# Decode attention: value pages loaded ahead into eight buffers, with later key loads moved to the sync queue

A Trainium2 kernel in raw Bass, reviewed for correctness before it was run.

## The reference

~~~python
import math
import jax, jax.numpy as jnp
from jax import lax
import numpy as np
D_MODEL = 1024
BATCH = 1
SEQ = 512
DEPTH = 1
DEC_BATCH = 8
DEC_SEQ = 1
PAST_LEN = 1024
PAGE_SIZE = 128
N_HEADS = 8
HEAD_DIM = 64
N_KV_HEADS = 2
ATT_WIDTH = N_HEADS * HEAD_DIM
IDX_HEADS = 8
IDX_DIM = 64
TOPK_MAX = 256
Q_BLOCK = 128
N_BUCKETS = 32
MAX_EXACT = N_BUCKETS // 2
MAX_DISTANCE = 128
HG_HEADS = 4
HG_DK = 128
HG_DV = 128
HG_KEY_WIDTH = HG_HEADS * HG_DK
HG_VAL_WIDTH = HG_HEADS * HG_DV
HG_CHUNK = 64
PEER_HEADS = 8
PEER_NKEYS = 128
PEER_EXPERTS = PEER_NKEYS * PEER_NKEYS
PEER_DQ = 256
PEER_TOPK = 16
PEER_BLOCK = 256
PLE_DIM = 256
EPS = 1e-6
IN_SPLITS = (ATT_WIDTH, N_KV_HEADS * HEAD_DIM, N_KV_HEADS * HEAD_DIM,
             IDX_HEADS * IDX_DIM, IDX_DIM, IDX_HEADS,
             HG_KEY_WIDTH, HG_KEY_WIDTH, HG_VAL_WIDTH, HG_VAL_WIDTH,
             D_MODEL, D_MODEL)
IN_WIDTH = sum(IN_SPLITS)
kernel_name = 'dsa_hgrn2_peer_hybrid_step'
def rmsnorm(x, g):
    xf = x.astype(jnp.float32)
    y = xf * lax.rsqrt(jnp.mean(xf * xf, axis=-1, keepdims=True) + EPS)
    return (y * g.astype(jnp.float32)).astype(x.dtype)
def rel_bucket(dist):
    n = jnp.maximum(dist, 0)
    nf = jnp.maximum(n, 1).astype(jnp.float32)
    large = MAX_EXACT + (jnp.log(nf / MAX_EXACT) / math.log(MAX_DISTANCE / MAX_EXACT)
                         * (N_BUCKETS - MAX_EXACT)).astype(jnp.int32)
    large = jnp.minimum(large, N_BUCKETS - 1)
    return jnp.where(n < MAX_EXACT, n, large)
rows_gather = jax.vmap(lambda a, i: a[i])
def index_topk(qi, wi, ki, qpos, topk):
    s = jnp.einsum('bqhd,bld->bqhl', qi.astype(jnp.float32), ki.astype(jnp.float32)) * IDX_DIM ** -0.5
    score = jnp.einsum('bqh,bqhl->bql', wi.astype(jnp.float32), jax.nn.relu(s))
    causal = jnp.arange(ki.shape[1], dtype=jnp.int32)[None, :] <= qpos[:, None]
    score = jnp.where(causal[None], score, -jnp.inf)
    _, idx = lax.top_k(score, topk)
    valid = idx <= qpos[None, :, None]
    return idx, valid
def sparse_attend(q, kg, vg, idx, valid, qpos, rel_bias):
    B, Q = q.shape[:2]
    G = N_HEADS // N_KV_HEADS
    qg = q.reshape(B, Q, N_KV_HEADS, G, HEAD_DIM).astype(jnp.float32)
    logits = jnp.einsum('bqcgd,bqncd->bqcgn', qg, kg.astype(jnp.float32)) * HEAD_DIM ** -0.5
    bucket = rel_bucket(qpos[None, :, None] - idx)
    bias = rel_bias.astype(jnp.float32)[bucket]
    bias = bias.reshape(B, Q, -1, N_KV_HEADS, G).transpose(0, 1, 3, 4, 2)
    logits = jnp.where(valid[:, :, None, None, :], logits + bias, -jnp.inf)
    p = jax.nn.softmax(logits, axis=-1)
    o = jnp.einsum('bqcgn,bqncd->bqcgd', p, vg.astype(jnp.float32))
    return o.reshape(B, Q, ATT_WIDTH).astype(q.dtype)
def attn_prompt(q, k, v, qi, ki, wi, rel_bias):
    B, T = q.shape[:2]
    topk = min(TOPK_MAX, T // 4)
    nb = T // Q_BLOCK
    def blk(a):
        return a.reshape((B, nb, Q_BLOCK) + a.shape[2:]).swapaxes(0, 1)
    qpos = jnp.arange(T, dtype=jnp.int32).reshape(nb, Q_BLOCK)
    def one(args):
        qb, qib, wib, pos = args
        idx, valid = index_topk(qib, wib, ki, pos, topk)
        kg = rows_gather(k, idx)
        vg = rows_gather(v, idx)
        return sparse_attend(qb, kg, vg, idx, valid, pos, rel_bias)
    out = lax.map(one, (blk(q), blk(qi), blk(wi), qpos))
    return out.swapaxes(0, 1).reshape(B, T, ATT_WIDTH)
def attn_sample(q, k_new, v_new, qi, ki_new, wi, cache_k, cache_v, cache_kidx, page_table, rel_bias):
    DB, T = q.shape[:2]
    past = page_table.shape[1] * PAGE_SIZE
    topk = min(TOPK_MAX, (past + T) // 4)
    ki_past = cache_kidx[page_table].reshape(DB, past, IDX_DIM)
    ki_all = jnp.concatenate([ki_past.astype(ki_new.dtype), ki_new], axis=1)
    qpos = past + jnp.arange(T, dtype=jnp.int32)
    idx, valid = index_topk(qi, wi, ki_all, qpos, topk)
    is_past = (idx < past)[..., None, None]
    pidx = jnp.minimum(idx, past - 1)
    phys = rows_gather(page_table, pidx // PAGE_SIZE)
    off = pidx % PAGE_SIZE
    nidx = jnp.clip(idx - past, 0, T - 1)
    kg = jnp.where(is_past, cache_k[phys, off].astype(k_new.dtype), rows_gather(k_new, nidx))
    vg = jnp.where(is_past, cache_v[phys, off].astype(v_new.dtype), rows_gather(v_new, nidx))
    return sparse_attend(q, kg, vg, idx, valid, qpos, rel_bias)
def hgrn2_scan(q, k, v, logf, S0, chunk):
    B, T, H, DK = q.shape
    DV = v.shape[-1]
    n = T // chunk
    def blk(a):
        return a.reshape((B, n, chunk) + a.shape[2:]).swapaxes(0, 1)
    tri = jnp.tril(jnp.ones((chunk, chunk), dtype=bool))
    def step(S, args):
        qc, kc, vc, lf = args
        b = jnp.cumsum(lf, axis=1)
        rel = b[:, :, None] - b[:, None, :]
        decay = jnp.exp(jnp.where(tri[None, :, :, None, None], rel, -jnp.inf))
        A = jnp.einsum('bthd,btshd,bshd->bhts', qc, decay, kc)
        o = (jnp.einsum('bhts,bshv->bthv', A, vc)
             + jnp.einsum('bthd,bhdv->bthv', qc * jnp.exp(b), S))
        bl = b[:, -1]
        S = (jnp.exp(bl)[..., None] * S
             + jnp.einsum('bshd,bshv->bhdv', kc * jnp.exp(bl[:, None] - b), vc))
        return S, o
    S, o = lax.scan(step, S0, (blk(q), blk(k), blk(v), blk(logf)))
    return o.swapaxes(0, 1).reshape(B, T, H, DV), S
def hgrn2_branch(hq, hf, hi, hg, lb, g_hgrn, S0):
    B, T = hq.shape[:2]
    f32 = jnp.float32
    lbh = lb.reshape(HG_HEADS, HG_DK)
    q = hq.reshape(B, T, HG_HEADS, HG_DK).astype(f32)
    f = lbh + (1.0 - lbh) * jax.nn.sigmoid(hf.reshape(B, T, HG_HEADS, HG_DK).astype(f32))
    v = hi.reshape(B, T, HG_HEADS, HG_DV).astype(f32)
    chunk = math.gcd(T, HG_CHUNK)
    o, S = hgrn2_scan(q, 1.0 - f, v, jnp.log(f), S0, chunk)
    o = rmsnorm(o, g_hgrn).reshape(B, T, HG_VAL_WIDTH)
    return (o * jax.nn.silu(hg.astype(f32))).astype(hq.dtype), S
def peer(x, wq, subkeys, u, v):
    N = x.shape[0]
    pad = (-N) % PEER_BLOCK
    xp = jnp.pad(x, ((0, pad), (0, 0))).reshape(-1, PEER_BLOCK, D_MODEL)
    f32 = jnp.float32
    def one(xb):
        qh = (xb @ wq).reshape(PEER_BLOCK, PEER_HEADS, 2, PEER_DQ // 2).astype(f32)
        s1 = jnp.einsum('nhd,kd->nhk', qh[:, :, 0], subkeys[0].astype(f32))
        s2 = jnp.einsum('nhd,kd->nhk', qh[:, :, 1], subkeys[1].astype(f32))
        v1, i1 = lax.top_k(s1, PEER_TOPK)
        v2, i2 = lax.top_k(s2, PEER_TOPK)
        cand = (v1[..., :, None] + v2[..., None, :]).reshape(PEER_BLOCK, PEER_HEADS, PEER_TOPK * PEER_TOPK)
        sc, ci = lax.top_k(cand, PEER_TOPK)
        e = (jnp.take_along_axis(i1, ci // PEER_TOPK, axis=-1) * PEER_NKEYS
             + jnp.take_along_axis(i2, ci % PEER_TOPK, axis=-1))
        g = jax.nn.softmax(sc, axis=-1)
        ue = u[e]
        ve = v[e]
        a = jax.nn.gelu(jnp.einsum('nd,nhkd->nhk', xb, ue, preferred_element_type=f32), approximate=False)
        return jnp.einsum('nhk,nhkd->nd', (g * a).astype(x.dtype), ve).astype(x.dtype)
    return lax.map(one, xp).reshape(-1, D_MODEL)[:N]
def decoder_layer(x, p, S0, attn_fn, lb, g_mix, w_in, w_branch_a, w_branch_b, w_out, g_hgrn,
                  g_ffn, peer_wq, peer_subkeys, peer_u, peer_v, g_ple, w_ple_gate, w_ple_proj):
    B, T, _ = x.shape
    h = rmsnorm(x, g_mix)
    offs = np.cumsum(IN_SPLITS)[:-1].tolist()
    aq, ak, av, iq, ik, iw, hq, hf, hi, hg, za, zb = jnp.split(h @ w_in, offs, axis=-1)
    q = aq.reshape(B, T, N_HEADS, HEAD_DIM)
    k = ak.reshape(B, T, N_KV_HEADS, HEAD_DIM)
    v = av.reshape(B, T, N_KV_HEADS, HEAD_DIM)
    qi = iq.reshape(B, T, IDX_HEADS, IDX_DIM)
    wi = iw * IDX_HEADS ** -0.5
    att = attn_fn(q, k, v, qi, ik, wi)
    hgo, S = hgrn2_branch(hq, hf, hi, hg, lb, g_hgrn, S0)
    mix = jax.nn.sigmoid(za) * (att @ w_branch_a) + jax.nn.sigmoid(zb) * (hgo @ w_branch_b)
    x = x + mix @ w_out
    x = x + peer(rmsnorm(x, g_ffn).reshape(B * T, D_MODEL), peer_wq, peer_subkeys, peer_u, peer_v).reshape(B, T, D_MODEL)
    x = x + jax.nn.sigmoid(rmsnorm(x, g_ple) @ w_ple_gate) * (p @ w_ple_proj)
    return x, k, v, ik, S
def setup_inputs(seed: int = 0) -> dict:
    key = jax.random.key(seed)
    ks = jax.random.split(key, 32)
    f32 = jnp.float32
    n_pages = PAST_LEN // PAGE_SIZE
    n_used = DEC_BATCH * n_pages
    n_phys = n_used + max(1, n_used // 4)
    def nrm(k, shape, scale=1.0):
        return jax.random.normal(k, shape, f32) * scale
    def gain(k, shape):
        return 1.0 + 0.1 * jax.random.normal(k, shape, f32)
    page_table = jax.random.permutation(ks[0], n_phys)[:n_used].reshape(DEC_BATCH, n_pages).astype(jnp.int32)
    return {
        'x_prompt': nrm(ks[1], (BATCH, SEQ, D_MODEL)),
        'x_sample': nrm(ks[2], (DEC_BATCH, DEC_SEQ, D_MODEL)),
        'cache_k': nrm(ks[3], (DEPTH, n_phys, PAGE_SIZE, N_KV_HEADS, HEAD_DIM)),
        'cache_v': nrm(ks[4], (DEPTH, n_phys, PAGE_SIZE, N_KV_HEADS, HEAD_DIM)),
        'cache_kidx': nrm(ks[5], (DEPTH, n_phys, PAGE_SIZE, IDX_DIM)),
        'state_hgrn': nrm(ks[6], (DEPTH, DEC_BATCH, HG_HEADS, HG_DK, HG_DV), 0.5),
        'page_table': page_table,
        'p_prompt': nrm(ks[7], (DEPTH, BATCH, SEQ, PLE_DIM)),
        'p_sample': nrm(ks[8], (DEPTH, DEC_BATCH, DEC_SEQ, PLE_DIM)),
        'g_mix': gain(ks[9], (DEPTH, D_MODEL)),
        'w_in': nrm(ks[10], (DEPTH, D_MODEL, IN_WIDTH), D_MODEL ** -0.5),
        'w_branch_a': nrm(ks[11], (DEPTH, ATT_WIDTH, D_MODEL), ATT_WIDTH ** -0.5),
        'w_branch_b': nrm(ks[12], (DEPTH, HG_VAL_WIDTH, D_MODEL), HG_VAL_WIDTH ** -0.5),
        'w_out': nrm(ks[13], (DEPTH, D_MODEL, D_MODEL), D_MODEL ** -0.5),
        'g_hgrn': gain(ks[14], (DEPTH, HG_DV)),
        'lb_logits': nrm(ks[15], (DEPTH + 1, HG_KEY_WIDTH), 0.5),
        'rel_bias': nrm(ks[16], (N_BUCKETS, N_HEADS), 0.5),
        'g_ffn': gain(ks[17], (DEPTH, D_MODEL)),
        'peer_wq': nrm(ks[18], (DEPTH, D_MODEL, PEER_HEADS * PEER_DQ), D_MODEL ** -0.5),
        'peer_subkeys': nrm(ks[19], (DEPTH, 2, PEER_NKEYS, PEER_DQ // 2), (PEER_DQ // 2) ** -0.5),
        'peer_u': nrm(ks[20], (DEPTH, PEER_EXPERTS, D_MODEL), D_MODEL ** -0.5),
        'peer_v': nrm(ks[21], (DEPTH, PEER_EXPERTS, D_MODEL), PEER_HEADS ** -0.5),
        'g_ple': gain(ks[22], (DEPTH, D_MODEL)),
        'w_ple_gate': nrm(ks[23], (DEPTH, D_MODEL, D_MODEL), D_MODEL ** -0.5),
        'w_ple_proj': nrm(ks[24], (DEPTH, PLE_DIM, D_MODEL), PLE_DIM ** -0.5),
        'g_final': gain(ks[25], (D_MODEL,)),
    }
def reference(x_prompt, x_sample, cache_k, cache_v, cache_kidx, state_hgrn, page_table, p_prompt, p_sample,
              g_mix, w_in, w_branch_a, w_branch_b, w_out, g_hgrn, lb_logits, rel_bias, g_ffn,
              peer_wq, peer_subkeys, peer_u, peer_v, g_ple, w_ple_gate, w_ple_proj, g_final):
    lb_all = jnp.cumsum(jax.nn.softmax(lb_logits.astype(jnp.float32), axis=0), axis=0)
    xp, xs = x_prompt, x_sample
    kp_l, vp_l, kip_l, sp_l = [], [], [], []
    ks_l, vs_l, kis_l, ss_l = [], [], [], []
    for i in range(DEPTH):
        lw = (g_mix[i], w_in[i], w_branch_a[i], w_branch_b[i], w_out[i], g_hgrn[i], g_ffn[i],
              peer_wq[i], peer_subkeys[i], peer_u[i], peer_v[i], g_ple[i], w_ple_gate[i], w_ple_proj[i])
        attn_p = lambda q, k, v, qi, ki, wi: attn_prompt(q, k, v, qi, ki, wi, rel_bias)
        attn_s = lambda q, k, v, qi, ki, wi: attn_sample(q, k, v, qi, ki, wi, cache_k[i], cache_v[i],
                                                         cache_kidx[i], page_table, rel_bias)
        S0p = jnp.zeros((xp.shape[0], HG_HEADS, HG_DK, HG_DV), jnp.float32)
        xp, kp, vp, kip, Sp = decoder_layer(xp, p_prompt[i], S0p, attn_p, lb_all[i], *lw)
        xs, kss, vss, kis, Ss = decoder_layer(xs, p_sample[i], state_hgrn[i].astype(jnp.float32), attn_s, lb_all[i], *lw)
        kp_l.append(kp); vp_l.append(vp); kip_l.append(kip); sp_l.append(Sp.astype(state_hgrn.dtype))
        ks_l.append(kss); vs_l.append(vss); kis_l.append(kis); ss_l.append(Ss.astype(state_hgrn.dtype))
    y_prompt = rmsnorm(xp, g_final)
    y_sample = rmsnorm(xs, g_final)
    return (y_prompt, y_sample, jnp.stack(kp_l), jnp.stack(vp_l), jnp.stack(kip_l), jnp.stack(sp_l),
            jnp.stack(ks_l), jnp.stack(vs_l), jnp.stack(kis_l), jnp.stack(ss_l))
_drawn_inputs = setup_inputs
def setup_inputs(seed=0):
    import zlib
    import numpy as np
    out = dict(_drawn_inputs(seed))
    spreads = {}
    factors = {'g_ple': 3.216}
    for name, (base, spread) in spreads.items():
        noise = np.random.default_rng([zlib.crc32(name.encode()), seed]).standard_normal(out[name].shape)
        drawn = base * np.exp(spread * noise) if base else spread * noise
        out[name] = __import__('jax').numpy.asarray(drawn.astype(out[name].dtype))
    for name, factor in factors.items():
        out[name] = (out[name] * factor).astype(out[name].dtype)
    return out
~~~

## The kernel before

This version passed the check below.

Parts that the change does not touch are left out, as marked.

~~~python
from contextlib import ExitStack
import math
import numpy as np
import concourse.bass as bass
from concourse import mybir
F32 = mybir.dt.float32
U32 = mybir.dt.uint32
I32 = mybir.dt.int32
ALU = mybir.AluOpType
ACT = mybir.ActivationFunctionType
X = mybir.AxisListType.X
P = 128
D = 1024
DC = D // P
TP = 512
NT = TP // P
TS = 8
N = TP + TS
HALF = N // 2
HD = 64
NH = 8
NQ = NH * HD // P
HG = 4
CH = 32
NCH = TP // CH
PAST = 1024
PG = 128
NPG = PAST // PG
L = PAST + 1
TOPP = min(256, TP // 4)
TOPS = min(256, L // 4)
SK = TP + P
REV = PAST + P
NB = 32
PH = 8
PK = 16
SLOT = PH * PK
E1 = 128
SENT = -3.0e38
LOW = -1.0e38
OFF = -1.0e30
EPS = 1e-6
AQ, AK, IQ, HQ, HGT, HF, ZA, ZB, MT = 0, 4, 5, 9, 13, 17, 21, 29, 37
def halves(ap):
    return ap.rearrange("p (j n) -> p j n", j=2)
class Alloc:
    def __init__(self, nc, ctx):
        self.nc, self.ctx = nc, ctx
    def sb(self, name, shape, dt=F32):
        return self.ctx.enter_context(self.nc.sbuf_tensor(name, shape, dt))
    def ps(self, name, shape):
        return self.ctx.enter_context(self.nc.psum_tensor(name, shape, F32))
    def sem(self, name):
        return self.nc.alloc_semaphore(name)
class Chain:
    def __init__(self, eng, sem):
        self.eng, self.sem, self.n = eng, sem, 0
    def __call__(self, ins):
        self.n += 1
        ins.then_inc(self.sem, 1)
        self.eng.wait_ge(self.sem, self.n)
class Slots:
    def __init__(self, a, n):
# ... lines 64 to 154 left out
def project_first(nc, I, O, c, h, proj, ikT, vtok, hitok, iwtok, rev, skew, work):
    RING = 4
    NTL = HQ
    W = REV // 3
    with ExitStack() as ctx:
# ... lines 160 to 172 left out
        TT = NT + 1
        @block.sync
        def _(sp):
# ... lines 176 to 184 left out
            sp.dma_start(skew[:, :, 0:SK - 1],
                         rev[:, REV - SK + 1:REV].unsqueeze(1).to_broadcast([NH, P, SK - 1])).then_inc(s_o, 16)
            sp.wait_ge(s_ct, 2 * TT)
            sp.dma_start(O["v_p"].rearrange("(t p) n -> p t n", p=P), vtok[:, 0:NT, :]).then_inc(s_o, 16)
            sp.dma_start(O["v_s"], vtok[0:TS, NT, :]).then_inc(s_o, 16)
            sp.wait_ge(s_cp, NTL)
            sp.dma_start(O["kT"], proj[:, AK, :]).then_inc(s_o, 16)
# ... lines 192 to 230 left out
        def _(dve):
            dve.wait_ge(s_bp, 1)
            nc.vector.tensor_copy(rev[:, 0:2 * W].rearrange("h (j w) -> h j w", j=2), pt[0:NH, 0, :, 0:W])
            nc.vector.tensor_copy(rev[:, 2 * W:REV], pt[0:NH, 1, 0, 0:W]).then_inc(s_bc, 1)
            for t in range(TT):
                m = P if t < NT else TS
                dve.wait_ge(s_pt, t + 1)
                nc.vector.tensor_copy(vtok[0:m, t, :], pt[0:m, t % 2, 0, 0:P])
                nc.vector.tensor_copy(hitok[0:m, t, 0:196], pt[0:m, t % 2, 0, P:324]).then_inc(s_ct, 1)
                nc.vector.tensor_copy(hitok[0:m, t, 196:512], pt[0:m, t % 2, 1, 0:316])
# ... lines 241 to 255 left out
class HalfTiles:
    RING = 4
    def __init__(self, nc, a, c, I, h, proj, work, name, first, count):
# ... lines 259 to 262 left out
        self.made, self.copied = a.sem(name + "_product"), a.sem(name + "_copied")
    def load(self, eng, n):
        if n >= self.RING:
            eng.wait_ge(self.made, 2 * (n - self.RING) + 2)
        eng.dma_start(self.ring[:, n % self.RING], self.I["w_t"][self.first + n]).then_inc(
            self.slots.sems[n % self.RING], 16)
    def product(self, pe, i):
# ... lines 270 to 282 left out
def index_keys(nc, I, c, h, proj, ikT, iwtok, maskp, maskS, work):
    R = TS * NH
    with ExitStack() as ctx:
# ... lines 286 to 292 left out
        m8 = a.sb("ix_max8", [P, 8])
        kx = a.sb("sx_kidx", [HD, 2, NPG, PG])
        qi = a.sb("sx_iq", [HD, TS, TS, NH])
        wx = a.sb("sx_iw", [TS, TS, NH])
# ... lines 297 to 305 left out
        steps = [(t, hd) for t in range(1, NT) for hd in range(NH)]
        def load_keys(eng, b):
            if b >= 2:
                eng.wait_ge(s_px, b - 1)
            load_pages(eng, c, I["kidxT"], kx[:, b % 2], b, s_xl[b % 2])
        @block.sync
        def _(sp):
# ... lines 313 to 326 left out
        def _(pe):
            def score(n):
                t, hd = steps[n]
                S = (t + 1) * P
# ... lines 331 to 341 left out
            for b in range(TS):
                pe.wait_ge(s_xl[b % 2], 16 * NPG * (b // 2 + 1))
                q = qi[:, b, :, :].rearrange("p b h -> p (b h)")
                for s0, s1 in pieces:
# ... lines 346 to 367 left out
        def _(act):
            def relu(n):
                t, hd = steps[n]
                S = (t + 1) * P
# ... lines 372 to 395 left out
        def _(dve):
# ... lines 397 to 403 left out
            for n, (t, hd) in enumerate(steps):
                S = (t + 1) * P
# ... lines 406 to 427 left out
            link(nc.vector.max(m8[0:TS, :], pSf[0:TS, 0:L]))
            link(nc.vector.match_replace(maskS[:, :], m8[0:TS, :], pSf[0:TS, 0:L], SENT))
def load_pages(eng, c, src, dst, b, sem):
    for g in range(NPG):
        page = eng.value_load(c.small["pages"][0:1, b * NPG + g:b * NPG + g + 1], min_val=0, max_val=c.n_phys - 1)
        eng.dma_start(dst[:, g, :], src[bass.ds(page, 1), :, :].rearrange("a p n -> p (a n)")).then_inc(sem, 16)
def attend_prompt(nc, I, c, h, proj, vtok, maskp, maskS, skew, attT, work):
    with ExitStack() as ctx:
# ... lines 436 to 465 left out
        def _(pe):
            def logits(n):
                t, m, g = heads[n]
                S = (t + 1) * P
# ... lines 470 to 482 left out
            def pv(n):
# ... lines 484 to 488 left out
                for k in range(t + 1):
                    last = nc.tensor.matmul(po[:, 0, o:o + HD], pT[:, n % 2, k * P:(k + 1) * P],
                                            vtok[:, k, g * HD:g * HD + HD], start=(k == 0), stop=(k == t))
                last.then_inc(s_o, 1)
            def att(t):
# ... lines 494 to 507 left out
                if n % 8 == 7:
                    att(n // 8)
        @block.vector
        def _(dve):
            def score(n):
                t, m, g = heads[n]
                S = (t + 1) * P
                h = m + 4 * g
                u = TP - S
                dve.wait_ge(s_l, n + 1)
                if n >= 2:
                    dve.wait_ge(s_e, n - 1)
                nc.vector.scalar_tensor_tensor(out=lg[:, n % 2, 0:S], in0=pl[:, n % 2, 0:S], scalar=HD ** -0.5,
                                               in1=toep[:, h, u:TP], op0=ALU.mult, op1=ALU.add).then_inc(s_b, 1)
                dve.wait_ge(s_b, n + 1)
                nc.vector.tensor_tensor_reduce(out=lm[:, n % 2, 0:S], in0=lg[:, n % 2, 0:S],
                                               in1=maskp[:, t, 0:S], scale=1.0, scalar=-3.0e38, op0=ALU.add,
                                               op1=ALU.max, accum_out=mx[:, t, h:h + 1]).then_inc(s_m, 1)
                dve.wait_ge(s_m, n + 1)
                nc.vector.tensor_scalar(nm[:, t, h:h + 1], mx[:, t, h:h + 1], -1.0, None, ALU.mult).then_inc(s_n, 1)
            def turned(n):
                t, m, g = heads[n]
                S = (t + 1) * P
                dve.wait_ge(s_x, n + 1)
                if n >= 2:
                    dve.wait_ge(s_o, n - 1)
                nc.vector.tensor_copy(pT[:, n % 2, 0:S], px[:, n % 2, 0:S]).then_inc(s_c, 1)
            pick = Chain(dve, s_k)
            dve.wait_ge(s_i, 16)
            score(0)
            for n in range(len(heads)):
                if n + 1 < len(heads):
                    score(n + 1)
                if n < TOPS // 8 - 1:
                    pick(nc.vector.max(m8[:, :], maskS[:, :]))
                    pick(nc.vector.match_replace(maskS[:, :], m8[:, :], maskS[:, :], SENT))
                elif n == TOPS // 8 - 1:
                    pick(nc.vector.tensor_scalar(maskS[:, :], maskS[:, :], SENT, OFF, ALU.not_equal, ALU.mult))
                turned(n)
                if n % 8 == 7:
                    t = n // 8
                    dve.wait_ge(s_e, n + 1)
                    nc.vector.reciprocal(rc[:, t, :], sm[:, t, :]).then_inc(s_r, 1)
                    dve.wait_ge(s_r, t + 1)
                    dve.wait_ge(s_o, n + 1)
                    r = rc[:, t, :].rearrange("p (g m) -> p m g", g=2).unsqueeze(3).to_broadcast([P, 4, 2, HD])
                    nc.vector.tensor_tensor(at[:, 0, :].rearrange("p (m g d) -> p m g d", m=4, g=2),
                                            po[:, 0, :].rearrange("p (m g d) -> p m g d", m=4, g=2),
                                            r, ALU.mult).then_inc(s_a, 1)
                    dve.wait_ge(s_t, t + 1)
                    nc.vector.tensor_copy(attT[:, :, t * P:(t + 1) * P],
                                          pa[:, 0, :].rearrange("p (m n) -> p m n", m=4)).then_inc(s_f, 1)
        @block.scalar
        def _(act):
            for n, (t, m, g) in enumerate(heads):
                S = (t + 1) * P
                h = m + 4 * g
                act.wait_ge(s_n, n + 1)
                if n >= 2:
                    act.wait_ge(s_x, n - 1)
                nc.scalar.activation(pr[:, n % 2, 0:S], lm[:, n % 2, 0:S], ACT.Exp, bias=nm[:, t, h:h + 1],
                                     accum_out=sm[:, t, h:h + 1]).then_inc(s_e, 1)
                tiles.copy(act, n, ACT.Sigmoid)
def sample_attention(nc, I, c, proj, vtok, rev, mk, attT, dec):
    R = TS * NH
    with ExitStack() as ctx:
        a = Alloc(nc, ctx)
        kc = a.sb("sa_k", [P, 4, NPG, PG])
        vc = a.sb("sa_v", [P, 2, NPG, P])
        qa = a.sb("sa_q", [P, TS, TS, NH])
        mx = a.sb("sa_max", [R, 4])
        pr = a.sb("sa_prob", [R, L])
        pT = a.sb("sa_probT", [P, NPG, R])
        pn = a.sb("sa_new", [R, TS])
        pnT = a.sb("sa_newT", [TS, R])
        pS = a.ps("sa_ps", [P, 3, 512])
        pC = a.ps("sa_score_ps", [P, 3, 512])
        pX = a.ps("sa_turn_ps", [P, 1, 512])
        pO = a.ps("sa_out_ps", [P, 1, 512])
        s_kl = [a.sem(f"sa_k_loaded{i}") for i in range(4)]
        s_vl = [a.sem(f"sa_v_loaded{i}") for i in range(2)]
        s_z, s_q, s_pk, s_v, s_e, s_tn, s_tc, s_ov, s_nm = (a.sem("sa_" + x) for x in (
            "zeroed", "qblocks", "kprod", "dve_chain", "exp", "turned", "turn_copied", "out", "negmax"))
        block = ctx.enter_context(nc.Block())
        pSf = pS[:, :, :].rearrange("p a b -> p (a b)")
        pCf = pC[:, :, :].rearrange("p a b -> p (a b)")
        pieces = ((0, 512), (512, 1024), (1024, L))
        def load_k(eng, b):
            if b >= 4:
                eng.wait_ge(s_pk, b - 3)
            load_pages(eng, c, I["kT"], kc[:, b % 4], b, s_kl[b % 4])
        def load_v(eng, b):
            if b >= 2:
                eng.wait_ge(s_ov, b - 1)
            load_pages(eng, c, I["vC"], vc[:, b % 2], b, s_vl[b % 2])
        @block.sync
        def _(sp):
            for b in range(0, TS, 2):
                load_k(sp, b)
        @block.gpsimd
        def _(pool):
            nc.gpsimd.memset(qa[:, :, :, :], 0.0).then_inc(s_z, 1)
            for b in range(TS):
                load_v(pool, b)
        @block.scalar
        def _(act):
            for b in range(1, 4, 2):
                load_k(act, b)
            dec.exponentials(act)
            for b in range(5, TS, 2):
                load_k(act, b)
            act.wait_ge(s_nm, 1)
            nc.scalar.activation(pr[:, :], pSf[0:R, 0:L], ACT.Exp, bias=mx[:, 1:2],
                                 accum_out=mx[:, 2:3]).then_inc(s_e, 1)
        @block.vector
        def _(dve):
            link = Chain(dve, s_v)
            dve.wait_ge(s_z, 1)
            for m in range(4):
                for g in range(2):
                    h = m + 4 * g
                    d = qa[:, :, :, :].rearrange("p a b h -> p (a b h)")[HD * g:HD * g + HD, h:h + 72 * 7 + 1:72]
                    nc.vector.tensor_scalar(d, proj[HD * g:HD * g + HD, AQ + m, TP:N], HD ** -0.5, None,
                                            ALU.mult).then_inc(s_q, 1)
            dec.factors(dve)
            dve.wait_ge(s_pk, TS + 1)
            link(nc.vector.tensor_reduce(mx[:, 0:1], pSf[0:R, 0:L], X, ALU.max))
            nc.vector.tensor_scalar(mx[:, 1:2], mx[:, 0:1], -1.0, None, ALU.mult).then_inc(s_nm, 1)
            dve.wait_ge(s_e, 1)
            link(nc.vector.reciprocal(mx[:, 3:4], mx[:, 2:3]))
            link(nc.vector.tensor_scalar(pr[:, :], pr[:, :], mx[:, 3:4], None, ALU.mult))
            link(nc.vector.tensor_scalar(pn[:, :], c.selT[:, :], pr[:, PAST:L], None, ALU.mult))
            dve.wait_ge(s_tn, 1)
            nc.vector.tensor_copy(pT[:, :, :], pX[:, 0, :].rearrange("p (g r) -> p g r", r=R)).then_inc(s_tc, 1)
            dve.wait_ge(s_tn, 2)
            nc.vector.tensor_copy(pnT[:, :], pC[0:TS, 0, 0:R]).then_inc(s_tc, 1)
            dve.wait_ge(s_ov, TS)
            for m in range(4):
                for g in range(2):
                    h = m + 4 * g
                    src = pO[HD * g:HD * g + HD, 0, 0:R].rearrange("p (b h) -> p b h", h=NH)[:, :, h]
                    nc.vector.tensor_copy(attT[HD * g:HD * g + HD, m, TP:N], src).then_inc(s_tc, 1)
        @block.tensor
        def _(pe):
            pe.wait_ge(s_q, NH)
            for b in range(TS):
                pe.wait_ge(s_kl[b % 4], 16 * NPG * (b // 4 + 1))
                q = qa[:, b, :, :].rearrange("p b h -> p (b h)")
                for s0, s1 in pieces:
                    k = (kc[:, b % 4].rearrange("p g n -> p (g n)")[:, s0:s1] if s0 < PAST
                         else proj[:, AK, TP + b:TP + b + 1])
                    last = nc.tensor.matmul(pSf[0:R, s0:s1], q, k, start=(b == 0), stop=False)
                last.then_inc(s_pk, 1)
            for s0, s1 in pieces:
                nc.tensor.matmul(pSf[0:R, s0:s1], c.sel_h[:, :, :].rearrange("p a b -> p (a b)"), rev[:, s0:s1],
                                 start=False, stop=False)
                last = nc.tensor.matmul(pSf[0:R, s0:s1], c.sel_b[:, :, :].rearrange("p a b -> p (a b)"), mk[:, s0:s1],
                                        start=False, stop=True)
            last.then_inc(s_pk, 1)
            pe.wait_ge(s_v, 4)
            for g in range(NPG):
                last = nc.tensor.transpose(pX[:, 0, g * R:(g + 1) * R], pr[:, g * PG:(g + 1) * PG], c.ident[0:R, 0:R])
            last.then_inc(s_tn, 1)
            nc.tensor.transpose(pC[0:TS, 0, 0:R], pn[:, :], c.ident[0:R, 0:R]).then_inc(s_tn, 1)
            pe.wait_ge(s_tc, 2)
            nc.tensor.matmul(pO[:, 0, 0:R], vtok[0:TS, NT, :], pnT[:, :], start=True, stop=False,
                             skip_group_check=True)
            for b in range(TS):
                pe.wait_ge(s_vl[b % 2], 16 * NPG * (b // 2 + 1))
                for g in range(NPG):
                    last = nc.tensor.matmul(pO[:, 0, b * NH:(b + 1) * NH], vc[:, b % 2, g, :],
                                            pT[:, g, b * NH:(b + 1) * NH], start=False,
                                            stop=(b == TS - 1 and g == NPG - 1), skip_group_check=True)
                last.then_inc(s_ov, 1)
class Decays:
    M = CH // 2 - 1
    def __init__(self, nc, a, c, xn, proj, work):
        self.nc, self.c, self.proj = nc, c, proj
        self.kk = xn[:, 0:HG, :]
        self.ff = proj[:, HF:HF + HG, :]
        self.q1, self.k1 = proj[:, AQ:AQ + HG, 0:TP], proj[:, IQ:IQ + HG, 0:TP]
        self.lb = a.sb("hg_lb", [P, 8, HG])
        w, n = work, HG * TP
        self.bb = w[:, 0:n].rearrange("p (h n) -> p h n", h=HG)
        self.q2 = w[:, n:2 * n].rearrange("p (h n) -> p h n", h=HG)
        self.dd = w[:, 2 * n:2 * n + HG * N].rearrange("p (h n) -> p h n", h=HG)
        self.el = a.sb("hg_decay", [P, HG, NCH])
        self.be = a.sb("hg_b_end", [P, HG, NCH])
        (self.s_v, self.s_a, self.s_lb, self.s_f, self.s_b, self.s_d1, self.s_d2, self.s_w, self.s_e) = (
            a.sem("hg_" + k) for k in ("dve_chain", "act", "lbdiff", "f_made", "b_made", "mid_diff",
                                       "end_diff", "weighted", "exps"))
    def exponentials(self, act):
        nc, lb, ff, bb, dd, q1, k1, q2, el = (self.nc, self.lb, self.ff, self.bb, self.dd, self.q1, self.k1,
                                              self.q2, self.el)
        s_a, s_lb, s_f, s_d1, s_d2, s_e = self.s_a, self.s_lb, self.s_f, self.s_d1, self.s_d2, self.s_e
        act.wait_ge(s_lb, 1)
        nc.scalar.activation(lb[:, 3:5, :], lb[:, 1:3, :], ACT.Exp).then_inc(s_a, 1)
        act.wait_ge(s_f, HG)
        for h in range(HG):
            nc.scalar.activation(dd[:, h, 0:TP], ff[:, h, 0:TP], ACT.Ln).then_inc(s_a, 1)
        for h in range(HG):
            act.wait_ge(s_d1, h + 1)
            nc.scalar.activation(q1[:, h, :], dd[:, h, 0:TP], ACT.Exp).then_inc(s_e, 1)
            nc.scalar.activation(k1[:, h, :], dd[:, h, 0:TP], ACT.Exp, scale=-1.0).then_inc(s_e, 1)
            nc.scalar.activation(q2[:, h, :], bb[:, h, :], ACT.Exp).then_inc(s_e, 1)
            nc.scalar.activation(el[:, h, :], chunks(bb, h)[:, :, CH - 1], ACT.Exp).then_inc(s_e, 1)
        for h in range(HG):
            act.wait_ge(s_d2, h + 1)
            nc.scalar.activation(dd[:, h, 0:TP], bb[:, h, :], ACT.Exp, scale=-1.0).then_inc(s_e, 1)
    def factors(self, dve):
        nc, c, proj, M = self.nc, self.c, self.proj, self.M
        lb, ff, kk, bb, dd, q1, k1, q2, be = (self.lb, self.ff, self.kk, self.bb, self.dd, self.q1, self.k1,
                                              self.q2, self.be)
        s_v, s_a, s_lb, s_f, s_b = self.s_v, self.s_a, self.s_lb, self.s_f, self.s_b
        s_d1, s_d2, s_w, s_e = self.s_d1, self.s_d2, self.s_w, self.s_e
        link = Chain(dve, s_v)
        l = c.small["lbl"]
        link(nc.vector.tensor_tensor(lb[:, 0, :], l[:, 0, :], l[:, 1, :], ALU.max))
        link(nc.vector.tensor_tensor(lb[:, 1, :], l[:, 0, :], lb[:, 0, :], ALU.subtract))
        nc.vector.tensor_tensor(lb[:, 2, :], l[:, 1, :], lb[:, 0, :], ALU.subtract).then_inc(s_lb, 1)
        dve.wait_ge(s_a, 1)
        link(nc.vector.tensor_tensor(lb[:, 5, :], lb[:, 3, :], lb[:, 4, :], ALU.add))
        link(nc.vector.reciprocal(lb[:, 6, :], lb[:, 5, :]))
        link(nc.vector.tensor_tensor(lb[:, 7, :], lb[:, 3, :], lb[:, 6, :], ALU.mult))
        link(nc.vector.tensor_scalar(lb[:, 0, :], lb[:, 7, :], -1.0, 1.0, ALU.mult, ALU.add))
        for h in range(HG):
            nc.vector.tensor_scalar(ff[:, h, :], proj[:, HF + h, :], lb[:, 0, h:h + 1], lb[:, 7, h:h + 1],
                                    ALU.mult, ALU.add).then_inc(s_f, 1)
        dve.wait_ge(s_f, HG)
        for h in range(HG):
            nc.vector.tensor_scalar(kk[:, h, :], ff[:, h, :], -1.0, 1.0, ALU.mult, ALU.add).then_inc(s_f, 1)
        for h in range(HG):
            dve.wait_ge(s_a, 2 + h)
            nc.vector.tensor_tensor_scan(bb[:, h, :], c.reset[:, :], dd[:, h, 0:TP], 0.0, ALU.mult,
# ... lines 742 to 763 left out
def hgrn(nc, I, O, c, dec, proj, hitok, hgoT):
    RS = 2 * (P // CH) + 1
    with ExitStack() as ctx:
        a = Alloc(nc, ctx)
        kk, ff, dd, q1, k1, q2, el = dec.kk, dec.ff, dec.dd, dec.q1, dec.k1, dec.q2, dec.el
        k2T = dec.bb[:, :, :].rearrange("p h (t n) -> p h t n", t=NT)
        AT = a.sb("hg_scores", [P, 2, HG, P])
        st = a.sb("hg_state", [P, RS, HG, P])
        oT = hgoT
        ss = a.sb("hg_sample_state", [P, TS, HG, P])
        kv = a.sb("hg_sample_kv", [P, 2, HG, P])
        epsc = c.eps
        pA = a.ps("hg_ps_a", [P, 2, 512])
        pB = a.ps("hg_ps_b", [P, 2, 512])
        pO = a.ps("hg_ps_o", [P, 4, 512])
        s_d, s_o = a.sem("hg_loaded"), a.sem("hg_stored")
        s_x, s_xc, s_s, s_sc, s_u, s_st, s_oo, s_oc = (a.sem("hg_" + x) for x in (
# ... lines 781 to 785 left out
        with nc.Block() as block:
            @block.tensor
            def _(pe):
# ... lines 789 to 811 left out
                def out(t):
# ... lines 813 to 816 left out
                    for h in range(HG):
                        o = pO[:, t % 2, h * P:(h + 1) * P]
                        nc.tensor.matmul(o, hitok[:, t, h * P:(h + 1) * P], AT[:, t % 2, h, :],
                                         start=True, stop=False, skip_group_check=True)
# ... lines 821 to 831 left out
                for b in range(TS):
                    if b >= 2:
                        pe.wait_ge(s_vc, b - 1)
                    nc.tensor.matmul(pO[:, 2 + b % 2, :], c.pick[:, b, :], hitok[0:TS, NT, :],
                                     start=True, stop=True).then_inc(s_vb, 1)
                pe.wait_ge(s_ss, TS)
# ... lines 838 to 844 left out
            def _(dve):
# ... lines 846 to 851 left out
                for t in range(NT):
# ... lines 853 to 868 left out
                    dve.wait_ge(s_oo, t + 1)
                    nc.vector.tensor_copy(oT[:, :, t * P:(t + 1) * P], pO[:, t % 2, :].rearrange("p (h n) -> p h n", h=HG)
                                          ).then_inc(s_oc, 1)
                dve.wait_ge(s_d, 16)
                for b in range(TS):
# ... lines 874 to 876 left out
                    for h in range(HG):
                        ins = nc.vector.tensor_scalar(kv[:, b % 2, h, :], pO[:, 2 + b % 2, h * P:(h + 1) * P],
                                                      kk[:, h, TP + b:TP + b + 1], None, ALU.mult)
                    ins.then_inc(s_vc, 1)
# ... lines 881 to 899 left out
        with nc.Block() as block:
            @block.scalar
            def _(act):
                for h in range(HG):
                    nc.scalar.activation(sq[:, h, :], oT[:, h, :], ACT.Square).then_inc(s_sq, 1)
                for h in range(HG):
                    act.wait_ge(s_ms, h + 1)
                    nc.scalar.activation(halves(rt[:, h, :]), pO[:, 2 * (h % 2):2 * (h % 2) + 2, 0:HALF], ACT.Sqrt,
                                         scale=1.0 / P, bias=epsc[:, 0:1]).then_inc(s_rt, 1)
                for h in range(HG):
                    nc.scalar.activation(sg[:, h, :], proj[:, HGT + h, :], ACT.Sigmoid).then_inc(s_rt, 1)
            @block.tensor
            def _(pe):
                for h in range(HG):
# ... lines 914 to 916 left out
                    for j in range(2):
                        last = nc.tensor.matmul(pO[:, 2 * (h % 2) + j, 0:HALF], c.ones[:, :],
                                                sq[:, h, j * HALF:(j + 1) * HALF], start=True, stop=True)
                    last.then_inc(s_ms, 1)
            @block.vector
            def _(dve):
# ... lines 923 to 930 left out
                for h in range(HG):
                    dve.wait_ge(s_rt, HG + h + 1)
                    link(nc.vector.tensor_tensor(hgoT[:, h, :], oT[:, h, :], sg[:, h, :], ALU.mult))
def merge(nc, I, c, proj, attT, hgoT, x):
    RING = 4
    with ExitStack() as ctx:
# ... lines 937 to 954 left out
        def _(pe):
            for n in range(2 * DC):
                pe.wait_ge(*c.slots.landed(n))
                m = n % DC
                if n < DC:
                    if n >= 2:
                        pe.wait_ge(s_g, 2 * (n - 1))
                    for ps, src, k0 in ((pa, attT, 0), (pb, hgoT, 4)):
                        for j in range(2):
                            for k in range(4):
# ... lines 965 to 996 left out
def queries(nc, I, c, xn, S, scratch):
    RING = 4
    NG = 2 * PH
    TT = NT + 1
# ... lines 1001 to 1051 left out
def pick_and_expand(nc, I, c, xn, stage, A_dram, W_dram, gs):
    UR, GR = 4, 8
    NG = 2 * PH
    TT = NT + 1
    BODY = E1 // UR
    PLAIN, LATE = 11, 1
    NK = TP // GR
    WITH = NK // UR
    GB = P // GR
    with ExitStack() as ctx:
# ... lines 1062 to 1064 left out
        B = a.sb("rw_b", [P, 2, GR // 2, P])
        A = a.sb("rw_a", [P, 2, GR // 2, P])
        iT = a.sb("rw_slots", [P, 3, N])
        S = stage[:, 1, 0:TT * NG * P].rearrange("p (t g k) -> p t g k", t=TT, g=NG)
# ... lines 1069 to 1298 left out
class Gather:
    E = 8
    def __init__(self, a, I, stage, A_dram, W_dram):
        E = self.E
# ... lines 1303 to 1311 left out
def gather_experts(nc, gs, x):
    E = gs.E
    NG = E1 // E
    with ExitStack() as ctx:
# ... lines 1316 to 1318 left out
        H = [gs.H0, a.sb("ev_h1", [P, E, N])]
# ... lines 1320 to 1390 left out
def per_layer_input(nc, I, c, xn, x):
    RING = 4
    PC = 2
# ... lines 1394 to 1433 left out
            for n in range(DC):
                dve.wait_ge(s_s, n + 1)
                if n >= 2:
                    dve.wait_ge(s_x, n - 1)
                nc.vector.tensor_tensor(halves(gd[:, n % 2, :]), pb[:, n % 2, :, 0:HALF], halves(sg[:, n % 2, :]),
                                        ALU.mult).then_inc(s_g, 1)
                dve.wait_ge(s_g, n + 1)
                nc.vector.tensor_tensor(x[:, n, :], x[:, n, :], gd[:, n % 2, :], ALU.add).then_inc(s_x, 1)
            dve.wait_ge(s_x, DC)
def store(nc, a, y, dst):
    s_o = a.sem("y_stored")
    with nc.Block() as block:
        @block.sync
        def _(sp):
            sp.dma_start(dst, y[:, :, :]).then_inc(s_o, 16)
            sp.wait_ge(s_o, 16)
class Tiles:
    pass
def build(nc, I, O, scratch):
    with ExitStack() as ctx:
        a = Alloc(nc, ctx)
        c = Tiles()
        c.ones, c.ident, c.iota = (a.sb(k, [P, P]) for k in ("ones", "ident", "iota"))
        c.sel_b, c.sel_h = a.sb("sel_b", [TS, TS, NH]), a.sb("sel_h", [TS, TS, NH])
        c.selT = a.sb("selT", [TS * NH, TS])
        c.rb = a.sb("rb", [NB + 1, NH])
        c.eps = a.sb("eps", [P, 1])
        c.slots = Slots(a, 4)
        rms_sems = [a.sem("rms_" + k) for k in ("squared", "mean", "root", "recip", "scaled")]
        c.x = a.sb("x", [P, DC, N])
        c.small = {k: a.sb("c_" + k, s) for k, s in (("g_mix", [P, DC]), ("g_ffn", [P, DC]), ("g_ple", [P, DC]),
                                                     ("g_final", [P, DC]), ("g_hgrn", [P, 1]), ("lbl", [P, 2, HG]))}
        c.small["pages"] = a.sb("c_pages", [1, TS * NPG], I32)
        x = c.x
        h = a.sb("h", [P, DC, N])
        with ExitStack() as mid:
            b = Alloc(nc, mid)
            c.causal, c.tri = (b.sb(k, [P, P]) for k in ("causal", "tri"))
            c.reset = b.sb("reset", [P, TP])
            c.pick = b.sb("pick", [TS, TS, P])
            constants(nc, a, I, c)
            c.n_phys = I["kidxT"].shape[0]
            proj = b.sb("proj", [P, MT, N])
            vtok = b.sb("vtok", [P, NT + 1, P])
            hitok = b.sb("hitok", [P, NT + 1, 512])
            iwtok = b.sb("iwtok", [P, NT + 1, NH])
            ikT = b.sb("ikT", [P, N])
            rms_block(nc, 0, rms_sems, x, h, c.small["g_mix"], c.ones, c.eps)
            attT, hgoT = b.sb("attT", [P, 4, N]), h[:, 4:8, :]
            work = b.sb("work", [P, HG * (2 * TP + N)])
            dec = Decays(nc, b, c, h, proj, work)
            with ExitStack() as att:
                d = Alloc(nc, att)
                rev = d.sb("rev", [NH, REV])
                maskS = d.sb("maskS", [TS, L])
                project_first(nc, I, O, c, h, proj, ikT, vtok, hitok, iwtok, rev, scratch["rev"], work)
                c.slots.stage_ends(HQ)
                with ExitStack() as pro:
                    maskp = Alloc(nc, pro).sb("maskp", [P, NT, TP])
                    index_keys(nc, I, c, h, proj, ikT, iwtok, maskp, maskS, work)
                    c.slots.stage_ends(ZA - HQ)
                    attend_prompt(nc, I, c, h, proj, vtok, maskp, maskS, scratch["rev"], attT, work)
                    c.slots.stage_ends(MT - ZA)
                sample_attention(nc, I, c, proj, vtok, rev, maskS, attT, dec)
            hgrn(nc, I, O, c, dec, proj, hitok, hgoT)
            merge(nc, I, c, proj, attT, hgoT, x)
            c.slots.stage_ends(2 * DC)
        rms_block(nc, 1, rms_sems, x, h, c.small["g_ffn"], c.ones, c.eps)
        with ExitStack() as mid:
            stage = Alloc(nc, mid).sb("stage", [P, 2, P * P])
            S = stage[:, 1, 0:(NT + 1) * 2 * PH * P].rearrange("p (t g k) -> p t g k", t=NT + 1, g=2 * PH)
            queries(nc, I, c, h, S, stage[:, 0, 0:2 * PH * N])
            c.slots.stage_ends(2 * PH)
            gs = Gather(a, I, stage, scratch["A"], scratch["W"])
            pick_and_expand(nc, I, c, h, stage, scratch["A"], scratch["W"], gs)
            gather_experts(nc, gs, x)
        rms_block(nc, 2, rms_sems, x, h, c.small["g_ple"], c.ones, c.eps)
        per_layer_input(nc, I, c, h, x)
        rms_block(nc, 3, rms_sems, x, h, c.small["g_final"], c.ones, c.eps)
        store(nc, a, h, O["yT"])
def bucket_onehot():
    dist = PAST - np.arange(REV)
    n = np.maximum(dist, 0)
    nf = np.maximum(n, 1).astype(np.float32)
    large = 16 + (np.log(nf / np.float32(16)) / np.float32(math.log(128 / 16)) * np.float32(16)).astype(np.int32)
    b = np.where(n < 16, n, np.minimum(large, NB - 1))
    b = np.where(dist < 0, NB, b)
    out = np.zeros((NB + 1, REV), np.float32)
    out[b, np.arange(REV)] = 1.0
    return out
def kernel(**inputs):
    import concourse.bacc as bacc
    from concourse.bass_utils import run_bass_kernel_spmd
    g = {k: np.asarray(v) for k, v in inputs.items()}
    def tiles(w):
        k, m = w.shape
        return np.ascontiguousarray(w.reshape(k // P, P, m // P, P).transpose(2, 1, 0, 3))
    def cols(v):
        return np.ascontiguousarray(v.reshape(-1, P).T)
    w_in = g["w_in"][0]
    o = np.cumsum([0, 512, 128, 128, 512, 64, 8, 512, 512, 512, 512, 1024, 1024]).tolist()
    aq, ak, av, iq, ik, iw, hq, hf, hi, hg, za, zb = (w_in[:, o[i]:o[i + 1]] for i in range(12))
    order = [x for m in range(4) for x in (m, m + 4)]
    aq = aq.reshape(D, NH, HD)[:, order].reshape(D, 512)
    w_a = g["w_branch_a"][0].reshape(NH, HD, D)[order].reshape(512, D)
    xT = np.concatenate([g["x_prompt"][0], g["x_sample"][:, 0]]).T
    pT = np.concatenate([g["p_prompt"][0, 0], g["p_sample"][0, :, 0]]).T
    arrays = {
        "xT": xT.reshape(DC, P, N).transpose(1, 0, 2),
        "pT": pT.reshape(2, P, N).transpose(1, 0, 2),
        "w_t": tiles(np.concatenate([aq, ak, iq, hq, hg, hf, za, zb], axis=1)),
        "w_ik": ik.reshape(DC, P, HD).transpose(1, 0, 2),
        "w_tok": np.concatenate([av, hi, iw], axis=1).reshape(DC, P, 648).transpose(1, 0, 2),
        "w_ab": np.concatenate([tiles(w_a), tiles(g["w_branch_b"][0])], axis=2),
        "w_out": tiles(g["w_out"][0]),
        "w_q": tiles(g["peer_wq"][0]),
        "w_gp": np.concatenate([tiles(g["w_ple_gate"][0]), tiles(g["w_ple_proj"][0])], axis=2),
        "subkeys": g["peer_subkeys"][0].transpose(2, 0, 1),
        "uT": tiles(g["peer_u"][0].T),
        "v": g["peer_v"][0],
        "g_mix": cols(g["g_mix"][0]), "g_ffn": cols(g["g_ffn"][0]), "g_ple": cols(g["g_ple"][0]),
        "g_final": cols(g["g_final"]), "g_hgrn": cols(g["g_hgrn"][0]),
        "lbl": g["lb_logits"].reshape(2, HG, P).transpose(2, 0, 1),
        "rel_bias": g["rel_bias"],
        "onehot": bucket_onehot(),
        "pages": g["page_table"].reshape(1, -1),
        "kidxT": g["cache_kidx"][0].transpose(0, 2, 1),
        "kT": g["cache_k"][0].reshape(-1, PG, P).transpose(0, 2, 1),
        "vC": g["cache_v"][0].reshape(-1, PG, P),
        "state": g["state_hgrn"][0].transpose(2, 0, 1, 3),
    }
    nc = bacc.Bacc("TRN2", target_bir_lowering=False, num_devices=1)
    I, sent = {}, {}
    for name, arr in arrays.items():
        arr = np.ascontiguousarray(arr)
        sent["in_" + name] = arr
        I[name] = nc.dram_tensor("in_" + name, arr.shape, mybir.dt.from_np(arr.dtype), kind="ExternalInput").ap()
    shapes = {"yT": [P, DC, N], "kT": [P, N], "v_p": [TP, P], "v_s": [TS, P], "ikT": [HD, N],
              "hg_p": [P, HG, P], "hg_s": [P, TS, HG, P]}
    O = {k: nc.dram_tensor("out_" + k, s, F32, kind="ExternalOutput").ap() for k, s in shapes.items()}
    scratch = {"rev": nc.dram_tensor("scratch_rev", [NH, P, SK], F32).ap(),
               "A": nc.dram_tensor("scratch_a", [E1, P, N], F32).ap(),
               "W": nc.dram_tensor("scratch_w", [E1, P, N], F32).ap()}
# ... lines 1577 to 1588 left out
~~~

## The change

The sample attention should no longer hold each sequence's value pages back until an earlier sequence's output product has freed one of two buffers. Eight destinations are formed: the two tiles of `vc`, two carved from the idle `hgoT` half of `h`, and the four key tiles of `kc` once their last keys have been used. Values 0 to 3 load at once and values 4 to 7 follow the key products, so all pages can be resident before the output products start. The later key loads move from the scalar engine to the sync queue, so they no longer queue behind `dec.exponentials(act)`.

~~~diff
--- before.py
+++ after.py
@@ -567,14 +567,16 @@
                     act.wait_ge(s_x, n - 1)
                 nc.scalar.activation(pr[:, n % 2, 0:S], lm[:, n % 2, 0:S], ACT.Exp, bias=nm[:, t, h:h + 1],
                                      accum_out=sm[:, t, h:h + 1]).then_inc(s_e, 1)
                 tiles.copy(act, n, ACT.Sigmoid)
-def sample_attention(nc, I, c, proj, vtok, rev, mk, attT, dec):
+def sample_attention(nc, I, c, proj, vtok, rev, mk, attT, spare, dec):
     R = TS * NH
     with ExitStack() as ctx:
         a = Alloc(nc, ctx)
         kc = a.sb("sa_k", [P, 4, NPG, PG])
         vc = a.sb("sa_v", [P, 2, NPG, P])
+        more = spare.rearrange("p h n -> p (h n)")[:, 0:2 * NPG * P].rearrange("p (b g n) -> p b g n", b=2, g=NPG)
+        values = [vc[:, 0], vc[:, 1], more[:, 0], more[:, 1]] + [kc[:, k] for k in range(4)]
         qa = a.sb("sa_q", [P, TS, TS, NH])
         mx = a.sb("sa_max", [R, 4])
         pr = a.sb("sa_prob", [R, L])
         pT = a.sb("sa_probT", [P, NPG, R])
@@ -596,14 +598,14 @@
             if b >= 4:
                 eng.wait_ge(s_pk, b - 3)
             load_pages(eng, c, I["kT"], kc[:, b % 4], b, s_kl[b % 4])
         def load_v(eng, b):
-            if b >= 2:
-                eng.wait_ge(s_ov, b - 1)
-            load_pages(eng, c, I["vC"], vc[:, b % 2], b, s_vl[b % 2])
+            if b >= 4:
+                eng.wait_ge(s_pk, b + 1)
+            load_pages(eng, c, I["vC"], values[b], b, s_vl[b % 2])
         @block.sync
         def _(sp):
-            for b in range(0, TS, 2):
+            for b in (0, 2, 4, 5, 6, 7):
                 load_k(sp, b)
         @block.gpsimd
         def _(pool):
             nc.gpsimd.memset(qa[:, :, :, :], 0.0).then_inc(s_z, 1)
@@ -613,10 +615,8 @@
         def _(act):
             for b in range(1, 4, 2):
                 load_k(act, b)
             dec.exponentials(act)
-            for b in range(5, TS, 2):
-                load_k(act, b)
             act.wait_ge(s_nm, 1)
             nc.scalar.activation(pr[:, :], pSf[0:R, 0:L], ACT.Exp, bias=mx[:, 1:2],
                                  accum_out=mx[:, 2:3]).then_inc(s_e, 1)
         @block.vector
@@ -674,9 +674,9 @@
                              skip_group_check=True)
             for b in range(TS):
                 pe.wait_ge(s_vl[b % 2], 16 * NPG * (b // 2 + 1))
                 for g in range(NPG):
-                    last = nc.tensor.matmul(pO[:, 0, b * NH:(b + 1) * NH], vc[:, b % 2, g, :],
+                    last = nc.tensor.matmul(pO[:, 0, b * NH:(b + 1) * NH], values[b][:, g, :],
                                             pT[:, g, b * NH:(b + 1) * NH], start=False,
                                             stop=(b == TS - 1 and g == NPG - 1), skip_group_check=True)
                 last.then_inc(s_ov, 1)
 class Decays:
@@ -1493,9 +1493,9 @@
                     index_keys(nc, I, c, h, proj, ikT, iwtok, maskp, maskS, work)
                     c.slots.stage_ends(ZA - HQ)
                     attend_prompt(nc, I, c, h, proj, vtok, maskp, maskS, scratch["rev"], attT, work)
                     c.slots.stage_ends(MT - ZA)
-                sample_attention(nc, I, c, proj, vtok, rev, maskS, attT, dec)
+                sample_attention(nc, I, c, proj, vtok, rev, maskS, attT, hgoT, dec)
             hgrn(nc, I, O, c, dec, proj, hitok, hgoT)
             merge(nc, I, c, proj, attT, hgoT, x)
             c.slots.stage_ends(2 * DC)
         rms_block(nc, 1, rms_sems, x, h, c.small["g_ffn"], c.ones, c.eps)
~~~

## The check

The check is the build for the chip, then a run in the instruction-level simulator with its race detector on. The run must end, and the outputs must be finite and agree with the reference within bounds. The ways it can end:

A. it passes
B. a data race: two accesses to the same memory (SBUF, PSUM or DRAM) that nothing orders, a PSUM bank conflict among them
C. a semaphore race: a wait that different increments can meet, or an increment or clear that is not ordered with a wait and can change what the wait sees
D. deadlock or hang: instructions wait on each other for ever, whether the build finds the cycle, the simulator stops, or the run times out
E. NaN or inf turns up in an output or on the way
F. wrong values: finite, but they differ from the reference by more than the check allows
G. a read of memory that was never written or still holds another tile's data, or an access out of bounds
H. the build refuses the kernel: no space, an operand or instruction that the hardware rules do not allow, or a check of the builder such as low-precision accumulation
I. the chip stops the program with an error

## The review, before the run

**Value semaphores: least trusted.** `load_v` still signals `s_vl[b % 2]`, and there are still two such semaphores for what are now eight buffers. Each load is eight page DMAs of 16, or 128 counts. Loads 0, 2, 4 and 6 all raise `s_vl[0]`; loads 1, 3, 5 and 7 raise `s_vl[1]`.

The old gate `eng.wait_ge(s_ov, b - 1)` let load 2 issue only after output product 0. That product follows the PE wait for 128, so one load per semaphore was ever outstanding.

The new code issues loads 0 to 3 with no wait at all. Load 2's 128 counts are therefore unordered with the PE's `pe.wait_ge(s_vl[b % 2], 16 * NPG * (b // 2 + 1))` at b=0, which asks for 128. Five pages of load 0 and three of load 2 also make 128, and `values[0]` would then be read with pages still in flight.

The gate on loads 4 to 7 does not help. It is `s_pk >= b + 1`, at most 8. The PE finishes all score products (`s_pk` = 9) before the output loop, so by the b=0 wait all four loads on that semaphore may be in flight. The waits for 128, 256 and 384 are all ambiguous. Only the last wait, for 512, is the full total and safe.

Sharing the Pool queue does not order completions. The Trainium skill's "DMA: Bandwidth & Descriptors" says that transfers through the same engine or queue are not ordered in completion. It also says two in-flight DMAs on one semaphore can satisfy a wait early, and asks for one semaphore per in-flight slot. In practice the PE waits late, so a simulated run may well read correct data. A detector that looks at ordering should still object.

**Key slots reused for values: safe.** `values[4 + k]` is `kc[:, k]`, which last held key `4 + k`. `eng.wait_ge(s_pk, b + 1)` for b = 4 to 7 waits for exactly that key's score product. That product itself followed the key's load through `s_kl`.

**Key loads on sync: safe.** Key b (b ≥ 4) waits for `s_pk >= b - 3`, the product of key b−4. The PE had by then passed `s_kl[b % 4] >= 128`, so the second 128 counts are ordered after the first wait. Slots 1 and 3 now take counts from the scalar queue and then from sync, ordered through the PE.

**Deadlock: none found.** Sync needs only early products. Pool's load 4 needs product 4, hence key 4 from sync and `s_q`, which needs the memset Pool issues first. Scalar loads keys 1 and 3 before it enters `exponentials`. DVE waits for `s_pk` 9 after `factors`, and nothing in the key path depends on `factors`.

**The spare region: safe.** `hgoT` is `h[:, 4:8, :]`, 4·520 = 2080 floats per partition, and `more` uses 2·8·128 = 2048. Merging `h n` is contiguous. `dec.kk` is `h[:, 0:4, :]`, so the decay work is disjoint. Earlier readers of `h` are in blocks that have ended. `hgrn` writes `hgoT` only after this block, and the final waits for 512 plus `s_ov` 8 cover every load.

**Shapes and PSUM.** All eight entries are [P, 8, 128]; `values[b][:, g, :]` is a [128, 128] stationary operand as before. Page indices, accumulation flags and banks are unchanged. No SBUF is added. Numerics are unchanged if the loads have landed.

A 5%, B 8%, C 81%, D 1%, E 0.5%, F 1%, G 2%, H 1%, I 0.5%.

Forecast: C.

## The result

The version failed with a semaphore race.

~~~text
SemaphoreRace: PE (I-5587) waits for semaphore $169 sa_v_loaded0 >= 128, which can be met by Pool (I-4271) (incremented it to 16), Pool (I-4285) (incremented it to 32), Pool (I-4299) (incremented it to 48), Pool (I-4313) (incremented it to 64), Pool (I-4327) (incremented it to 80), Pool (I-4341) (incremented it to 96), Pool (I-4355) (incremented it to 112), Pool (I-4369) (incremented it to 128) and also by Pool (I-4946) (incremented it to 400), Pool (I-4960) (incremented it to 416), Pool (I-4974) (incremented it to 432), Pool (I-4988) (incremented it to 448), Pool (I-5002) (incremented it to 464), Pool (I-5016) (incremented it to 480), Pool (I-5030) (incremented it to 496), Pool (I-5044) (incremented it to 512): on hardware the wait may pass after either.
~~~

## The repair

A later version passed the same check. Against the failing version:

~~~diff
--- before.py
+++ after.py
@@ -595,19 +595,19 @@
         pCf = pC[:, :, :].rearrange("p a b -> p (a b)")
         pieces = ((0, 512), (512, 1024), (1024, L))
         def load_k(eng, b):
             if b >= 4:
                 eng.wait_ge(s_pk, b - 3)
             load_pages(eng, c, I["kT"], kc[:, b % 4], b, s_kl[b % 4])
         def load_v(eng, b):
             if b >= 4:
                 eng.wait_ge(s_pk, b + 1)
-            load_pages(eng, c, I["vC"], values[b], b, s_vl[b % 2])
+            load_pages(eng, c, I["vC"], values[b], b, s_vl[b // 4])
         @block.sync
         def _(sp):
             for b in (0, 2, 4, 5, 6, 7):
                 load_k(sp, b)
         @block.gpsimd
         def _(pool):
             nc.gpsimd.memset(qa[:, :, :, :], 0.0).then_inc(s_z, 1)
             for b in range(TS):
                 load_v(pool, b)
@@ -667,19 +667,20 @@
             pe.wait_ge(s_v, 4)
             for g in range(NPG):
                 last = nc.tensor.transpose(pX[:, 0, g * R:(g + 1) * R], pr[:, g * PG:(g + 1) * PG], c.ident[0:R, 0:R])
             last.then_inc(s_tn, 1)
             nc.tensor.transpose(pC[0:TS, 0, 0:R], pn[:, :], c.ident[0:R, 0:R]).then_inc(s_tn, 1)
             pe.wait_ge(s_tc, 2)
             nc.tensor.matmul(pO[:, 0, 0:R], vtok[0:TS, NT, :], pnT[:, :], start=True, stop=False,
                              skip_group_check=True)
             for b in range(TS):
-                pe.wait_ge(s_vl[b % 2], 16 * NPG * (b // 2 + 1))
+                if b % 4 == 0:
+                    pe.wait_ge(s_vl[b // 4], 16 * NPG * 4)
                 for g in range(NPG):
                     last = nc.tensor.matmul(pO[:, 0, b * NH:(b + 1) * NH], values[b][:, g, :],
                                             pT[:, g, b * NH:(b + 1) * NH], start=False,
                                             stop=(b == TS - 1 and g == NPG - 1), skip_group_check=True)
                 last.then_inc(s_ov, 1)
 class Decays:
     M = CH // 2 - 1
     def __init__(self, nc, a, c, xn, proj, work):
         self.nc, self.c, self.proj = nc, c, proj
~~~

## Which parts matter

Each of these was run through the same check:

- only the part of the repair at lines 604 to 604 (from `load_pages(eng, c, I["vC"], values[b], b, s_vl[b % 2])`) of the failing version: failed with a semaphore race, as before
- only the part of the repair at lines 676 to 676 (from `pe.wait_ge(s_vl[b % 2], 16 * NPG * (b // 2 + 1))`) of the failing version: passed the check

## Why

**The fault.** The change gives `load_v` eight destinations but keeps two counting semaphores: `load_pages(eng, c, I["vC"], values[b], b, s_vl[b % 2])`. One load is eight page DMAs of 16, so 128 counts. Loads 0, 2, 4 and 6 all raise `sa_v_loaded0`, to 512 in total.

PE still asks for a share of that total: `pe.wait_ge(s_vl[b % 2], 16 * NPG * (b // 2 + 1))`, which is 128 at b = 0. A partial count says which load landed only if the later loads cannot have started before the wait has passed, or before the counted loads have landed.

The earlier version ensured that with `eng.wait_ge(s_ov, b - 1)`. Load 2 waited for output product 0 and load 6 for product 4, each issued after PE's wait for the previous load on that semaphore.

The change replaces this with no gate for loads 0 to 3 and `eng.wait_ge(s_pk, b + 1)` for loads 4 to 7. That gate counts score products. PE issues all of them, bringing `s_pk` to 9, before its output loop. Load 6 needs only 7, so nothing orders it after the wait for 128.

**The message.** It names two groups of eight Pool increments, 16 to 128 and 400 to 512. The second group is the fourth load on that semaphore, load 6. The instruction numbers agree: they step by 14 per page, so six loads are 6 · 8 · 14 = 672. The gates in front of loads 4, 5 and 6 add three, and 4271 + 675 = 4946.

Why the message names load 6 and not load 2 or 4 is not shown. By the same count the waits for 256 and 384, and their twins on `s_vl[1]`, are ambiguous too. The message reports only the first.

**The repair.** It has two parts. Loads 0 to 3 now raise `s_vl[0]` and loads 4 to 7 raise `s_vl[1]`. PE waits once before each group of four for `16 * NPG * 4` = 512, the whole total of that semaphore. Only all 32 DMAs of the group can make that number. Together this is a cure: every buffer read in a group is covered by the wait in front of it.

**What each part does.** The semaphore index alone (line 604) still fails. The old waits for 128 and more remain, and at b = 1 PE would wait on `s_vl[1]`, which then counts loads 4 to 7.

The wait alone (line 676) passes, so it is the line that removes the reported race: both waits ask for a full total. It does not put a wait on its own load's semaphore before every read, however. With loads still on `s_vl[b % 2]`, the wait before b = 0 covers loads 0, 2, 4 and 6. The products at b = 1 and b = 3 then read `values[1]` and `values[3]` before PE has waited on `s_vl[1]`.

In the printed code only their earlier place on the Pool queue stands between those loads and the reads. That half passes the check while two reads still have no wait on their own loads' semaphore, and line 604 supplies that wait. Why the data-race detector let it pass is not shown.

**Not involved.** The key loads on sync, the `spare` region and the reuse of `kc` all stand unchanged in the version that passed.

## On a chip

Yes, it could do harm: the wait for 128 may be met partly by another load's pages, and PE would then multiply by value pages that have not landed, giving wrong output without an error. This rests on the tool's words "on hardware the wait may pass after either" and on the Trainium skill's page "DMA: Bandwidth & Descriptors", which reports stale reads on trn2 when two DMAs in flight share a semaphore. How often PE would arrive early enough here is not shown.

## The review in hindsight

The review named the fault and the letter. The deciding step was to compare the number of loads with the number of semaphores, and then to ask what the new gate really orders: "The PE finishes all score products (`s_pk` = 9) before the output loop, so by the b=0 wait all four loads on that semaphore may be in flight."

Its worked example used load 2, while the message pairs load 0 with load 6. The quoted sentence covers both, so nothing is lost.

Its finding that the reuse of `kc`, the spare region and the moved key loads were safe agrees with the runs, since the repaired version keeps them and passed.

## What to carry to other kernels

When buffers are added so that more loads run ahead, count the loads in flight per semaphore, not only per buffer. A wait for part of a semaphore's total identifies a load only if the later loads are gated behind that wait or behind the landing of the loads it counts; removing the gate breaks the wait even when every buffer is separate. Either give each load in flight its own semaphore, or group loads on a semaphore that no load outside the group can raise before the wait has passed, and wait for the group's full total. Then check which wait orders each read after its own load: a version in which two reads had no wait on their own loads' semaphore still passed the check.
